# A change to a kernel

A Trainium2 kernel in raw Bass. Each change is traced through the code before it is run; then its result is given, and at the end why.

## The inputs

From the reference program:

~~~python
D_MODEL = 1024
BATCH = 1
SEQ = 512
DEPTH = 2
DEC_BATCH = 1
DEC_SEQ = 512
PAST_LEN = 128
N_MIXERS = 2
RMS_EPS = 1e-6
NEG_BIG = -1e30
A_GROUPS = ((128, 1), (512, 4), (2048, 16))
A_HEADS = 8
A_HEAD_DIM = 128
A_GROUP_WIDTH = A_HEADS * A_HEAD_DIM
A_BRANCH = A_GROUP_WIDTH
A_IN = len(A_GROUPS) * 3 * A_GROUP_WIDTH + A_BRANCH
ALIBI_MAX_EXP = 8.0
B_HEADS = 16
B_NOPE = 64
B_ROPE = 32
B_V = 64
B_Q_LORA = 384
B_KV_LORA = 256
B_BRANCH = B_HEADS * B_V
B_IN = B_Q_LORA + B_KV_LORA + B_ROPE + B_BRANCH
ROPE_THETA = 10000.0
Q_BLOCK = 128
kernel_name = "hybrid_dilated_mla_encoder"
_drawn_inputs = setup_inputs
def setup_inputs(seed: int = 0) -> dict:
    key = jax.random.key(seed)
    ks = jax.random.split(key, 13)
    n_a = (DEPTH + 1) // 2
    n_b = DEPTH // 2
    f32 = jnp.float32
    def nrm(k, shape, scale):
        return jax.random.normal(k, shape, f32) * scale
    return {
        "x_prompt": nrm(ks[0], (BATCH, SEQ, D_MODEL), 1.0),
        "x_sample": nrm(ks[1], (DEC_BATCH, DEC_SEQ, D_MODEL), 1.0),
        "norm_g": 1.0 + nrm(ks[2], (DEPTH, D_MODEL), 0.01),
        "a_w_in": nrm(ks[3], (n_a, D_MODEL, A_IN), D_MODEL ** -0.5),
        "a_w_out": nrm(ks[4], (n_a, A_BRANCH, D_MODEL), A_BRANCH ** -0.5),
        "b_w_in": nrm(ks[5], (n_b, D_MODEL, B_IN), D_MODEL ** -0.5),
        "b_q_norm_g": 1.0 + nrm(ks[6], (n_b, B_Q_LORA), 0.01),
        "b_w_q_up": nrm(ks[7], (n_b, B_Q_LORA, B_HEADS * (B_NOPE + B_ROPE)), B_Q_LORA ** -0.5),
        "b_kv_norm_g": 1.0 + nrm(ks[8], (n_b, B_KV_LORA), 0.01),
        "b_w_kv_up": nrm(ks[9], (n_b, B_KV_LORA, B_HEADS * (B_NOPE + B_V)), B_KV_LORA ** -0.5),
        "b_w_out": nrm(ks[10], (n_b, B_BRANCH, D_MODEL), B_BRANCH ** -0.5),
        "final_norm_g": 1.0 + nrm(ks[11], (D_MODEL,), 0.01),
    }
def setup_inputs(seed=0):
    import zlib
    import numpy as np
    out = dict(_drawn_inputs(seed))
    spreads = {}
    factors = {'norm_g': 8.0, 'b_q_norm_g': 8.0, 'b_kv_norm_g': 8.0, 'final_norm_g': 5.65}
    for name, (base, spread) in spreads.items():
        noise = np.random.default_rng([zlib.crc32(name.encode()), seed]).standard_normal(out[name].shape)
        drawn = base * np.exp(spread * noise) if base else spread * noise
        out[name] = __import__('jax').numpy.asarray(drawn.astype(out[name].dtype))
    for name, factor in factors.items():
        out[name] = (out[name] * factor).astype(out[name].dtype)
    return out
~~~

## The kernel

This version passes the check below. Parts that the changes do not touch are left out, as marked.

~~~python
from contextlib import ExitStack
import concourse.bass as bass
from concourse import mybir
F32 = mybir.dt.float32
F32R = mybir.dt.float32r
ALU = mybir.AluOpType
ACT = mybir.ActivationFunctionType
AX = mybir.AxisListType
P = 128
D = 1024
KT = D // P
S = 512
NB = 2
QT = S // P
NT = NB * QT
# ... lines 16 to 20 left out
HI, LO = 0, 1
SPLIT_PRODUCT = ((HI, HI), (HI, LO), (LO, HI))
# ... lines 23 to 35 left out
SUM_OF = {"s3": ("a11", "a21", ALU.subtract), "s1": ("a21", "a22", ALU.add), "s2": ("s1", "a11", ALU.subtract),
          "s4": ("a12", "s2", ALU.subtract)}
BY_VECTOR = ("a11", "s2", "a12")
KH = KT // 2
# ... lines 40 to 137 left out
    after = {"p1": [("fetch", 0)], "p6": [("fetch", 1)], "p2": [("fetch", 2), ("fetch", 7)],
             "p7": [("fetch", 3), ("half", 0), ("group", 0)], "p5": [("fetch", 4), ("half", 1), ("group", 1)],
             "p4": [("fetch", 5)], "p3": []}
# ... lines 141 to 193 left out
def chunk_major(v, ps, other=None):
# ... lines 195 to 203 left out
def stage_a(nc, io, X, after, ident, minus_half, x_loaded, x_at):
    with ExitStack() as ctx:
        def sb(name, shape, dt=F32):
            return ctx.enter_context(nc.sbuf_tensor(name, shape, dt))
        def sem(name):
            return ctx.enter_context(nc.semaphore(name))
# ... lines 210 to 223 left out
        low, w_low = (over(f"w_low{n}", at["w_low"], [P, 7, KH * P], dt) for n, dt in (("", F32R), ("_raw", F32)))
# ... lines 225 to 249 left out
        bank = [ctx.enter_context(nc.psum_tensor(f"bankA{i}", [P, S], F32)) for i in range(8)]
        x_ps, y_ps, z_ps = bank[0:3]
        sum_ps, turn_ps, o_ps = bank[3:5], bank[5:7], bank[7]
# ... lines 253 to 305 left out
        def rows(half, b, j):
# ... lines 307 to 313 left out
        def group(u, part, width=KH * S):
# ... lines 315 to 331 left out
        def _(sp):
# ... lines 333 to 396 left out
        def _(pool):
# ... lines 398 to 401 left out
            def mix(w):
# ... lines 403 to 411 left out
                one, two, op = SUM_OF[w]
# ... lines 413 to 423 left out
            def take(h, r, c):
# ... lines 425 to 428 left out
                if r == 0 and c == "c12":
                    hi, _ = block_major(hi, src)
# ... lines 431 to 469 left out
        def _(act):
# ... lines 471 to 548 left out
            def weigh_probs(h, b):
                act.wait_ge(scattered, h + 1)
                for g in range(2):
                    for t in range(QT):
                        scale = wt_blk[:, b, t:t + 1] if g == 0 else wt[:, 1, b, t:t + 1]
# ... lines 554 to 622 left out
        def _(dve):
# ... lines 624 to 627 left out
            def scale(i, cols):
# ... lines 629 to 650 left out
            def mix(h, r, w):
# ... lines 652 to 665 left out
                one, two, op = SUM_OF[w]
                dve.tensor_tensor(raw(w), raw(one), raw(two), op).then_inc(mixed, 1)
            def combine(h, r, c):
                p = {"u2": "p6", "u3": "p7", "c22": "p5", "c21": "p4", "c12": "p3"}[c]
                dve.wait_ge(product_done, product_no(h, r, p) + 1)
                if c == "u2":
# ... lines 672 to 678 left out
                    dst, ps, add = part2, y_ps, part1
                elif c == "u3":
                    dst, ps, add = part3, y_ps, part1
                elif c == "c22":
                    dve.wait_ge(combined, combined_no(h, r, "u3") + 1)
                    dst, ps, add = part3, z_ps, part3
                elif c == "c21":
                    dst, ps, add = part1, y_ps, part1
                else:
                    dve.wait_ge(combined, combined_no(h, r, "u2") + 1)
                    dst, ps, add = part2, z_ps, part2
                dst, ps, add = dst[:, :], ps[:, :], add[:, :]
# ... lines 691 to 701 left out
            def first_output(h, r):
                dve.wait_ge(qk_hi, high_no(h, r, "c11") + 1)
                hi, lo, ps = qk[HI][:, 0, 0, :], qk[LO][:, 0, 0, :], x_ps[:, :]
                if r == 0:
                    hi, _ = block_major(hi, ps)
# ... lines 707 to 713 left out
            def edge_scores(rows, slot):
                for i, t in enumerate((0, QT - 1)):
                    half = rows[:, t, i * P:(i + 1) * P].rearrange("p (s j w) -> p s j w", s=2, j=QT)
                    at = 2 * P * (2 * i) + i * P
                    add = bias[:, at:at + P].rearrange("p (s j w) -> p s j w", s=2, j=QT)
                    ps = sum_ps[slot][:, 2 * P * i:2 * P * (i + 1)].rearrange("p (j g w) -> p g j w", g=4, w=16)
                    dve.tensor_tensor(half, ps[:, 0:4:3], add, ALU.add)
            def inner_scores(rows, slot):
                dst = rows.rearrange("p t (h k) -> p (t h) k", h=2)[:, 1:7:5].rearrange("p t (j w) -> p t j w", j=QT)
                add = bias[:, :].rearrange("p (t k) -> p t k", k=P)[:, 1:5:3].rearrange("p t (j w) -> p t j w", j=QT)
                ps = sum_ps[slot][:].rearrange("p (t j u) -> p t j u", t=2, j=QT)[:, :, :, 16:48]
                return dst, add, ps
            def block_scores(h, n):
# ... lines 727 to 730 left out
                rows = prob[:, 0, b]
# ... lines 732 to 859 left out
        def _(pe):
# ... lines 861 to 1046 left out
B_NOPE, B_ROPE, B_V = 64, 32, 64
B_QK = B_NOPE + B_ROPE
B_SCALE = float(B_QK) ** -0.5
# ... lines 1050 to 1052 left out
def stage_b_in(nc, io, X, after, ident, minus_half, keep):
    cT, kT, gateT = keep["cT"], keep["kT"], keep["gateT"]
    with ExitStack() as ctx:
        def sb(name, shape, dt=F32):
            return ctx.enter_context(nc.sbuf_tensor(name, shape, dt))
        def sem(name):
            return ctx.enter_context(nc.semaphore(name))
        hT = [sb(f"hTb{s}", [P, KT, NB * S], F32R) for s in "hl"]
        w = [sb(f"wb{s}", [P, KT * (CKV + B_ROPE) + KT * P], F32R) for s in "hl"]
# ... lines 1062 to 1067 stand in the diff
        gq_col = sb("gq_col", [P, KQ])
        gkv_col = sb("gkv_col", [P, KKV])
        rope_tab = sb("rope_tab", [P, 2, QT, B_ROPE // 2])
        key_rope = scratch[:, 7 * D:8 * D].rearrange("p (i c) -> p i c", i=NT)
        spare = raw[:, KT * (CKV + B_ROPE):]
        rot = spare[:, 0:4 * QT * B_ROPE // 2].rearrange("p (m j c) -> p m j c", m=4, j=QT)
        kr_raw = spare[:, 4 * QT * B_ROPE // 2:4 * QT * B_ROPE // 2 + NT * B_ROPE].rearrange("p (i c) -> p i c", i=NT)
        ss, ms, rstd = after["ss"], after["ms"], after["rstd"]
        stat = sb("stat", [P, 3, 2, NT])
        bank, ring_done = keep["bank"], keep["ring_done"]
        proj_ps, turn_ps = bank[0:4], bank[4:8]
# ... lines 1079 to 1126 left out
        def _(sp):
# ... lines 1128 to 1137 left out
            sp.dma_start(keep["raw_kv"][:, :], io["b_w_kv"][0]).then_inc(next_loaded, 16)
# ... lines 1139 to 1152 left out
        def _(pool):
# ... lines 1154 to 1167 left out
            for g in range(2, KT):
                pool.wait_ge(g_hi, g + 1)
                pool.tensor_tensor(gw_all(LO, g), gateT[:, GATES[g], :], gw_all(HI, g),
                                   ALU.subtract).then_inc(g_split_next, 1)
                if g == 4:
                    for n, (raw_first, cols) in enumerate(((keep["raw_q"], first_q), (keep["raw_kv"], first_kv))):
                        pool.wait_ge(first_hi, n + 1)
                        pool.tensor_tensor(w[LO][:, cols], raw_first[:, :], w[HI][:, cols],
                                           ALU.subtract).then_inc(first_split, 1)
            part = rope[B_NOPE:B_QK]
            pool.wait_ge(rope_parts, 1)
            pool.tensor_tensor(part[:, 0], part[:, 0], part[:, 1], ALU.add).then_inc(rope_sum, 1)
            pool.wait_ge(rope_sum, 1)
        @block.scalar
        def _(act):
            def split_w(c, k):
                act.wait_ge(raw_loaded, 16 * (c + 1))
                cols = slice(k * widths[c], (k + 1) * widths[c])
                act.activation(w[HI][:, cols], raw[:, cols], ACT.Copy).then_inc(w_hi, 1)
            def turn(n, dst, scale=None):
                act.wait_ge(turned, n + 1)
                if scale is None:
                    act.activation(dst, turn_ps[n % 4][:, :], ACT.Copy).then_inc(turn_hi, 1)
                else:
                    act.activation(dst, turn_ps[n % 4][:, :], ACT.Copy, scale=scale).then_inc(turn_hi, 1)
# ... lines 1193 to 1203 left out
            def split_gate(g):
# ... lines 1205 to 1209 left out
                act.activation(gw_all(HI, g), gateT[:, GATES[g], :], ACT.Copy).then_inc(g_hi, 1)
# ... lines 1211 to 1235 left out
                for b in range(NB):
                    for k in range(ktiles[c]):
                        if c or b:
                            latent_turn(c, b, k)
# ... lines 1240 to 1247 stand in the diff
                    act.wait_ge(gate_done, 2 * n + b + 1)
                    act.activation(gateT[:, GATES[n], b * S:(b + 1) * S], proj_ps[(2 * n + b) % 4][:, :], ACT.Exp,
                                   scale=-1.0).then_inc(gate_exp, 1)
                if n + 2 < KT:
                    split_gate(n + 2)
                if n == 2:
                    act.wait_ge(next_loaded, 32)
                    act.activation(w[HI][:, first_q], keep["raw_q"][:, :], ACT.Copy).then_inc(first_hi, 1)
                    act.activation(w[HI][:, first_kv], keep["raw_kv"][:, :], ACT.Copy).then_inc(first_hi, 1)
        @block.vector
        def _(dve):
            def rate(b):
                cols = slice(b * QT, (b + 1) * QT)
                dve.tensor_scalar(ms[:, cols], ss[:, cols], 1.0 / D, RMS_EPS, ALU.mult, ALU.add).then_inc(mean_ready, 1)
            def scale(b, c):
# ... lines 1263 to 1269 left out
            def split_w(c, k):
                cols = slice(k * widths[c], (k + 1) * widths[c])
                dve.wait_ge(w_hi, c * KT + k + 1)
                dve.tensor_tensor(w[LO][:, cols], raw[:, cols], w[HI][:, cols], ALU.subtract).then_inc(w_split, 1)
            def turn(n, hi, lo, scale):
                dve.wait_ge(turn_hi, n + 1)
                dve.scalar_tensor_tensor(lo, turn_ps[n % 4][:, :], scale, hi, ALU.mult,
                                         ALU.subtract).then_inc(turn_taken, 1)
# ... lines 1278 to 1280 left out
            def normalize(c, i):
                n, cols = c * NT + i, (CQ, CKV)[c]
                dve.wait_ge(lat_squared, n + 1)
                dve.tensor_scalar(stat[:, 1, c, i:i + 1], stat[:, 0, c, i:i + 1], 1.0 / cols, RMS_EPS,
                                  ALU.mult, ALU.add).then_inc(lat_mean, 1)
# ... lines 1286 to 1294 left out
            def split_gate(g):
                dve.wait_ge(g_hi, g + 1)
                dve.tensor_tensor(gw_all(LO, g), gateT[:, GATES[g], :], gw_all(HI, g), ALU.subtract).then_inc(g_split, 1)
# ... lines 1298 to 1329 left out
            for b in range(NB):
# ... lines 1331 to 1340 left out
                dve.tensor_tensor(dst[:, :, B_NOPE:B_NOPE + half], rot[:, 0], rot[:, 1], ALU.subtract)
                dve.tensor_tensor(dst[:, :, B_NOPE + half:B_QK], rot[:, 2], rot[:, 3], ALU.add).then_inc(rope_done, 1)
            for c in range(2):
                for b in range(NB):
                    for k in range(ktiles[c]):
                        if c or b:
                            latent_turn(c, b, k)
# ... lines 1348 to 1356 stand in the diff
                    m = 2 * n + b
                    g = gateT[:, GATES[n], b * S:(b + 1) * S]
                    dve.wait_ge(gate_exp, m + 1)
                    dve.tensor_scalar(g, g, 1.0, None, ALU.add).then_inc(gate_step, 1)
# ... lines 1361 to 1365 left out
            dve.wait_ge(ring_done, 1)
# ... lines 1367 to 1370 left out
        def _(pe):
# ... lines 1372 to 1437 left out
            def first_up(ps, ktiles, at, latent_T, b):
# ... lines 1439 to 1445 left out
                ins.then_inc(ring_done, 1)
# ... lines 1447 to 1453 left out
UNITS = ((0, 0), (0, 1), (1, 0), (1, 1))
ORDER = [
    ("q_up", 0, 0), ("fold", -2), ("k_up", 0), ("turn", -1, 0), ("rope", 0, 0), ("q_up", 0, 1), ("y", -4),
    ("turn", -1, 1), ("k_up", 1), ("v_up", 0), ("rope", 0, 1), ("y", -3), ("y", -2), ("score", 0, 0),
    ("weigh", -1, 0), ("score", 0, 1), ("turn", -1, 2), ("score", 0, 2), ("exp", 0, 0), ("v_turn", 0),
    ("weigh", -1, 1), ("exp", 0, 1), ("score", 0, 3), ("norm", 0, 0), ("turn", -1, 3), ("score", 1, 0),
    ("exp", 0, 2), ("norm", 0, 1), ("exp", 0, 3), ("exp", 1, 0), ("norm", 0, 2), ("score", 1, 1), ("norm", 0, 3),
# ... lines 1461 to 1469 stand in the diff
    ("turn", 2, 0), ("exp", 3, 0), ("out", 12), ("turn", 2, 1), ("score", 3, 1), ("out", 13), ("weigh", 2, 0),
    ("split_out", 0), ("norm", 3, 0), ("turn", 2, 2), ("score", 3, 2), ("exp", 3, 1), ("weigh", 2, 1),
    ("turn", 2, 3), ("norm", 3, 1), ("score", 3, 3), ("out", 14), ("exp", 3, 2), ("norm", 3, 2), ("weigh", 2, 2),
    ("exp", 3, 3), ("out", 15), ("split_out", 1), ("weigh", 2, 3), ("norm", 3, 3),
]
FIRST = [
    ("q_up", 0, 0), ("k_up", 0), ("rope", 0, 0), ("q_up", 0, 1), ("k_up", 1), ("v_up", 0), ("score", 0, 0),
    ("v_turn", 0), ("rope", 0, 1), ("score", 0, 1), ("exp", 0, 0), ("score", 0, 2), ("exp", 0, 1), ("norm", 0, 0),
    ("score", 0, 3), ("exp", 0, 2), ("v_up", 1), ("norm", 0, 1), ("score", 1, 0), ("exp", 0, 3), ("norm", 0, 2),
# ... lines 1479 to 1523 left out
RING = 5
EARLY = [("q_up", 0, 0), ("k_up", 0), ("q_up", 0, 1), ("k_up", 1), ("v_up", 0)]
USERS = ("k_up", "q_up", "v_up", "score", "out", "own")
# ... lines 1527 to 1529 left out
def places(banks, kinds):
    first, each, last = ([s for s in steps if s[0] in kinds]
                         for steps in (steps_b(False, True), steps_b(True, True), FINAL))
    assert len(each) % banks == 0
    def place(p, step):
# ... lines 1535 to 1539 left out
        before = len(range(slot, len(first), banks)) - len(each) // banks + n // banks
        return p * len(each) + (len(first) - len(each) + n), slot, p * (len(each) // banks) + before
    return place
ring = places(RING, USERS)
turning = places(2, TURNERS)
def stage_b_heads(nc, io, X, ident, minus_half, keep):
    cT, kT, gateT = keep["cT"], keep["kT"], keep["gateT"]
    with ExitStack() as ctx:
        def sb(name, shape, dt=F32):
# ... lines 1549 to 1555 stand in the diff
        pT = [sb(f"pTb{s}", [P, 2, S], F32R) for s in "hl"]
        o_low = sb("o_low", [P, S])
        y = sb("yb", [P, NB, S])
# ... lines 1559 to 1565 stand in the diff
        wo = [sb(f"wo{s}", [P, D], F32R) for s in "hl"]
        negmax = sb("negmaxb", [P, 4, QT])
        total = sb("total", [P, 4, QT])
        inv = sb("inv", [P, 4, QT])
# ... lines 1570 to 1572 left out
        bank = keep["bank"][4:8] + keep["bank"][0:4]
        ring_ps, turn_ps, o_ps = bank[0:RING], bank[5:7], bank[7]
        q_loaded, kv_loaded, o_loaded = sem("q_loaded"), sem("kv_loaded"), sem("o_loaded")
        q_w_hi, kv_w_hi, o_w_hi = sem("q_w_hi"), sem("kv_w_hi"), sem("o_w_hi")
# ... lines 1577 to 1583 stand in the diff
        turned, turn_hi, turn_taken = sem("turnedb"), sem("turnb_hi"), sem("turnb_taken")
        o_done, o_copied, o_taken = sem("ob_done"), sem("o_copied"), sem("o_taken")
        y_ready, y_hi, y_split = sem("yb_ready"), sem("yb_hi"), sem("yb_split")
        g_loaded, squared, mean_ready = sem("f_g_loaded"), sem("f_squared"), sem("f_mean_ready")
# ... lines 1588 to 1601 left out
        def _(sp):
# ... lines 1603 to 1630 left out
        def _(pool):
            def split(w, raw, hi, ready, n, cols):
                pool.wait_ge(hi, n)
                pool.tensor_tensor(w[LO][:, cols], raw, w[HI][:, cols], ALU.subtract).then_inc(ready, 1)
                pool.wait_ge(ready, n)
            def body(p, steps):
                first = isinstance(p, int) and p == 0
                for s in steps:
# ... lines 1639 to 1645 left out
                    elif s[0] == "q_up" and not (first and s == EARLY[0]):
                        hd, b = s[1:]
                        n = unit(p, 2 * hd + b)
                        part = rope[b][B_NOPE:B_QK]
                        pool.wait_ge(rope_parts, n + 1)
                        pool.tensor_tensor(part[:, 0], part[:, 0], part[:, 1], ALU.add).then_inc(rope_sum, 1)
                        pool.wait_ge(rope_sum, n + 1)
                    elif s[0] == "rope":
                        hd, b = s[1:]
# ... lines 1655 to 1661 stand in the diff
                            split(wkv, raw_kv[:, :], kv_w_hi, kv_w_split, 1, slice(0, KKV * 2 * P))
                    elif s[0] == "norm" and s[2] < QT - 1:
                        u, t = s[1:]
                        n = unit(p, u) * (QT - 1) + t
                        tile = prob[:, u % 2, t, :]
                        pool.wait_ge(inv_ready, unit(p, u) * QT + t + 1)
                        pool.tensor_tensor(tile, tile, inv[:, u, t:t + 1].to_broadcast([P, S]),
                                           ALU.mult).then_inc(prob_ready, 1)
                        pool.wait_ge(prob_ready, n + 1)
                    elif s[0] == "fold" and not by_vector(p, s[1]):
                        n = unit(p, s[1])
                        hd, b = UNITS[s[1] % 4]
                        rows = slice(hd * B_V, (hd + 1) * B_V)
# ... lines 1675 to 1677 left out
                        pool.tensor_tensor(y[rows, b, :], y[rows, b, :], g, ALU.mult).then_inc(y_ready, 1)
                        pool.wait_ge(y_ready, n + 1)
                    elif s[0] == "y" and not by_vector(p, s[1]):
                        n = unit(p, s[1])
                        hd, b = UNITS[s[1] % 4]
                        rows = slice(hd * B_V, (hd + 1) * B_V)
                        pool.wait_ge(y_hi, n + 1)
                        pool.tensor_tensor(yT[LO][rows, b, :], y[rows, b, :], yT[HI][rows, b, :],
                                           ALU.subtract).then_inc(y_split, 1)
# ... lines 1687 to 1695 left out
        def _(act):
            def split(w, raw, loaded, hi, n, cols):
                if loaded is not None:
                    act.wait_ge(loaded[0], loaded[1] * 16)
                act.activation(w[HI][:, cols], raw, ACT.Copy).then_inc(hi, 1)
            def body(p, steps):
                for s in steps:
                    if s[0] in USERS:
                        n, slot, _ = ring(p, s)
                        ps = ring_ps[slot]
                    if s[0] == "split_kv":
                        act.wait_ge(ring_done, ring(p, LAST_KV)[0] + 1)
                        split(wkv, raw_kv[:, :], (kv_loaded, p + 1), kv_w_hi, p + 2, slice(0, KKV * 2 * P))
                    elif s[0] == "split_q":
                        act.wait_ge(ring_done, ring(p, LAST_Q)[0] + 1)
                        split(wq, raw_q[:, :], (q_loaded, p + 1), q_w_hi, p + 2, slice(0, KQ * 2 * P))
                    elif s[0] == "split_out":
                        if not (isinstance(p, int) and p == 0):
                            act.wait_ge(ring_done, ring(p, ("out", (s[1] + 1) * NT - 1))[0] + 1)
                        split(wo, raw_o[:, :], (o_loaded, 2 * p + s[1] + 1), o_w_hi, 2 * p + s[1] + 1,
# ... lines 1716 to 1737 stand in the diff
                        act.wait_ge(ring_done, n + 1)
                        act.activation(vT[:, b, :], ps[:, :], ACT.Copy).then_inc(ring_taken[slot], 1)
                    elif s[0] == "v_turn":
                        b = s[1]
                        n, bank, _ = turning(p, s)
                        act.wait_ge(turned, n + 1)
                        act.activation(v[:, b, :, :, 0:B_V].rearrange("p t h c -> p (t h) c"),
                                       turn_ps[bank][:].rearrange("p (a c) -> p a c", c=B_V),
                                       ACT.Copy).then_inc(turn_hi, 1)
                    elif s[0] == "exp":
                        u, t = s[1:]
                        _, slot, _ = ring(p, ("score", u, t))
                        ps = ring_ps[slot]
                        act.wait_ge(negmax_ready, unit(p, u) * QT + t + 1)
                        act.activation(prob[:, u % 2, t, :], ps[:, :], ACT.Exp, bias=negmax[:, u, t:t + 1],
                                       accum_out=total[:, u, t:t + 1]).then_inc(ring_taken[slot], 1)
                    elif s[0] == "norm" and s[2] == QT - 1:
# ... lines 1755 to 1757 left out
                        act.activation(tile, tile, ACT.Copy, scale=inv[:, u, t:t + 1]).then_inc(last_prob_ready, 1)
                    elif s[0] == "turn":
                        u, kb = s[1:]
                        act.wait_ge(turned, turning(p, s)[0] + 1)
                        act.activation(pT[HI][:, kb % 2, :], turn_ps[turning(p, s)[1]][:, :], ACT.Copy).then_inc(turn_hi, 1)
                    elif s[0] == "fold":
                        N = unit(p, s[1])
                        hd, b = UNITS[s[1] % 4]
                        rows = slice(hd * B_V, (hd + 1) * B_V)
                        act.wait_ge(o_done, N + 1)
                        act.activation(o_low[0:B_V, :], o_ps[B_V:2 * B_V, :], ACT.Copy).then_inc(o_copied, 1)
                    elif s[0] == "y":
                        N = unit(p, s[1])
                        hd, b = UNITS[s[1] % 4]
                        rows = slice(hd * B_V, (hd + 1) * B_V)
                        act.wait_ge(y_ready, N + 1)
                        if at_end(p) and s[1] >= 0:
                            act.wait_ge(ring_done, ring(p, ("out", NT + (b + 1) * QT - 1))[0] + 1)
                        act.activation(yT[HI][rows, b, :], y[rows, b, :], ACT.Copy).then_inc(y_hi, 1)
                    elif s[0] == "square":
                        i = s[1]
                        _, slot, used = ring(p, ("own", NT + i))
                        act.wait_ge(ring_taken[slot], used + 1)
# ... lines 1781 to 1787 left out
        def _(dve):
            def body(p, steps):
                for s in steps:
                    if s[0] in USERS:
                        n, slot, used = ring(p, s)
                        ps = ring_ps[slot]
                    if s[0] == "k_up":
                        b = s[1]
# ... lines 1796 to 1801 stand in the diff
                        hd, b = s[1:]
                        N = unit(p, 2 * hd + b)
                        dve.wait_ge(ring_done, n + 1)
                        if not (isinstance(p, int) and p == 0 and hd == 0):
                            dve.wait_ge(rope_split, N - 1)
                        if not (isinstance(p, int) and p == 0 and s == EARLY[0]):
                            dve.tensor_tensor(rope[b][B_NOPE:B_QK, 0, :], ps[B_NOPE:B_QK, :], table[B_NOPE:B_QK, :],
                                              ALU.mult)
# ... lines 1810 to 1816 stand in the diff
                        b = s[1]
                        n, bank, _ = turning(p, s)
                        dve.wait_ge(turn_hi, n + 1)
                        dve.tensor_tensor(v[:, b, :, :, B_V:2 * B_V].rearrange("p t h c -> p (t h) c"),
                                          turn_ps[bank][:].rearrange("p (a c) -> p a c", c=B_V),
                                          v[:, b, :, :, 0:B_V].rearrange("p t h c -> p (t h) c"),
                                          ALU.subtract).then_inc(turn_taken, 1)
                    elif s[0] == "score":
                        u, t = s[1:]
                        dve.wait_ge(ring_done, n + 1)
                        dve.tensor_reduce(negmax[:, u, t:t + 1], ps[:, :], AX.X, ALU.max,
                                          negate=True).then_inc(negmax_ready, 1)
                        if isinstance(p, int) and p == 0 and s == ("score", 0, 3):
                            dve.wait_ge(q_w_hi, 1)
                            dve.tensor_tensor(wq[LO][:, :], raw_q[:, :], wq[HI][:, :],
                                              ALU.subtract).then_inc(q_w_split, 1)
                    elif s[0] == "norm":
                        u, t = s[1:]
                        _, slot, used = ring(p, ("score", u, t))
                        dve.wait_ge(ring_taken[slot], used + 1)
                        dve.reciprocal(inv[:, u, t:t + 1], total[:, u, t:t + 1]).then_inc(inv_ready, 1)
                    elif s[0] == "turn":
                        u, kb = s[1:]
                        dve.wait_ge(turn_hi, turning(p, s)[0] + 1)
                        dve.tensor_tensor(pT[LO][:, kb % 2, :], turn_ps[turning(p, s)[1]][:, :], pT[HI][:, kb % 2, :],
                                          ALU.subtract).then_inc(turn_taken, 1)
                    elif s[0] == "fold":
                        N = unit(p, s[1])
                        hd, b = UNITS[s[1] % 4]
                        rows = slice(hd * B_V, (hd + 1) * B_V)
                        dve.wait_ge(o_copied, N + 1)
                        dve.tensor_tensor(y[rows, b, :], o_ps[0:B_V, :], o_low[0:B_V, :], ALU.add).then_inc(o_taken, 1)
# ... lines 1849 to 1854 left out
                    elif s[0] == "y" and by_vector(p, s[1]):
                        N = unit(p, s[1])
                        hd, b = UNITS[s[1] % 4]
                        rows = slice(hd * B_V, (hd + 1) * B_V)
# ... lines 1859 to 1861 left out
                        dve.tensor_tensor(yT[LO][rows, b, :], y[rows, b, :], yT[HI][rows, b, :],
                                          ALU.subtract).then_inc(y_split, 1)
                    elif s[0] in ("out", "own"):
                        half, i = divmod(s[1], NT)
                        cols = slice(half * HALF, (half + 1) * HALF)
                        dve.wait_ge(ring_done, n + 1)
                        dve.tensor_tensor(X[:, i, cols], ps[:, :], X[:, i, cols], ALU.add).then_inc(ring_taken[slot], 1)
                    elif s[0] == "rate":
                        cols = slice(s[1], s[2])
                        dve.wait_ge(squared, s[2])
                        dve.tensor_scalar(ms[:, cols], ss[:, cols], 1.0 / D, RMS_EPS, ALU.mult,
                                          ALU.add).then_inc(mean_ready, 1)
# ... lines 1874 to 1882 left out
        def _(pe):
            def free_turning(p, s):
                n, _, used = turning(p, s)
                if not (isinstance(p, int) and p == 0 and used == 0):
                    pe.wait_ge(turn_taken, n - 1)
            def body(p, steps):
                first = isinstance(p, int) and p == 0
                for s in steps:
# ... lines 1891 to 1894 left out
                    if s[0] in USERS:
                        n, slot, used = ring(p, s)
                        ps = ring_ps[slot]
                        if not (first and used == 0):
                            pe.wait_ge(ring_taken[slot], used)
                    if s[0] == "k_up":
# ... lines 1901 to 1907 left out
                        ins.then_inc(ring_done, 1)
                    elif s[0] == "q_up":
                        hd, b = s[1:]
# ... lines 1911 to 1916 left out
                        ins.then_inc(ring_done, 1)
                    elif s[0] == "v_up":
                        b = s[1]
                        for k in range(KKV):
                            for m, (a, z) in enumerate(SPLIT_PRODUCT):
                                ins = pe.matmul(ps[:, :], wkv[a][:, k * 2 * P + P:(k + 1) * 2 * P],
                                                cT[1][z][:, k, b * S:(b + 1) * S],
                                                start=(k == 0 and m == 0), stop=(k == KKV - 1 and m == 2))
                        ins.then_inc(ring_done, 1)
                    elif s[0] == "score":
                        u, t = s[1:]
# ... lines 1928 to 1943 stand in the diff
                        if kb == 0:
                            pe.wait_ge(prob_ready, (unit(p, u) + 1) * (QT - 1))
                            pe.wait_ge(last_prob_ready, unit(p, u) + 1)
                        bank = turning(p, s)[1]
                        for t in range(QT):
                            ins = pe.transpose(turn_ps[bank][:, t * P:(t + 1) * P],
                                               prob[:, u % 2, t, kb * P:(kb + 1) * P], ident[:, :])
                        ins.then_inc(turned, 1)
                    elif s[0] == "v_turn":
                        b = s[1]
                        free_turning(p, s)
                        _, slot, used = ring(p, ("v_up", b))
                        pe.wait_ge(ring_taken[slot], used + 1)
                        bank = turning(p, s)[1]
# ... lines 1958 to 1961 left out
                    elif s[0] == "weigh":
                        u, kb = s[1:]
                        N = unit(p, u)
                        hd, b = UNITS[u % 4]
# ... lines 1966 to 1973 left out
                    elif s[0] in ("out", "own"):
# ... lines 1975 to 1984 left out
                        ins.then_inc(ring_done, 1)
# ... lines 1986 to 1990 left out
def constants(nc, io, X, ident, minus_half, x_loaded):
    with nc.semaphore("filled") as filled, nc.Block() as block:
        @block.sync
        def _(sp):
# ... lines 1995 to 1997 left out
        def _(pool):
            pool.memset(minus_half[:, :], -0.5).then_inc(filled, 1)
            pool.memset(ident[:, :], 0.0).then_inc(filled, 1)
# ... lines 2001 to 2004 left out
def build(nc, io):
    with ExitStack() as ctx:
        x_at = -(-nc.sbuf_base // 32) * 32
        X = ctx.enter_context(nc.sbuf_tensor("X", [P, NT, D], F32))
        ident = ctx.enter_context(nc.sbuf_tensor("ident", [P, P], F32))
        minus_half = ctx.enter_context(nc.sbuf_tensor("minus_half", [P, NT], F32))
        after = {n: ctx.enter_context(nc.sbuf_tensor(f"row_{n}", [P, NT], F32)) for n in ("ss", "ms", "rstd")}
        x_loaded = [ctx.enter_context(nc.semaphore(f"x_loaded{i}")) for i in range(NT)]
        io["y_heads"] = nc.dram_tensor("y_heads", (A_HEADS, NB, P, S), F32, kind="Internal").ap()
        constants(nc, io, X, ident, minus_half, x_loaded)
        stage_a(nc, io, X, after, ident, minus_half, x_loaded, x_at)
# ... lines 2016 to 2022 stand in the diff
                "bank": [inner.enter_context(nc.psum_tensor(f"bankB{i}", [P, S], F32)) for i in range(8)],
# ... lines 2024 to 2033 stand in the diff
    import numpy as np
    slopes = (2.0 ** (-8.0 * np.arange(1, 25) / 24)).astype(np.float32).reshape(3, A_HEADS).astype(np.float64)
    grid = np.arange(S).reshape(P, QT).T.reshape(-1)
# ... lines 2037 to 2110 left out
~~~

## The check

Each version is built for the chip and then run in the instruction-level simulator with its race detector on. The run must end, and the outputs must be finite and agree with the reference within bounds. A version can fail by a data race, a semaphore race, a deadlock, NaN or inf, wrong values, a read of memory that it has not written, or a refusal by the build. The simulator fills memory that was never written with NaN and refuses most reads of bytes that still belong to an earlier tile.

## Change 1, to the kernel above

~~~diff
--- before.py
+++ after.py
@@ -1062,6 +1062,7 @@
         scratch = gateT[:].rearrange("p m t -> p (m t)")
         scaled_x = scratch[:, 0:QT * D].rearrange("p (j d) -> p j d", j=QT)
         early, rope_parts, rope_sum = keep["rope_table"], keep["rope_parts"], keep["rope_sum"]
+        rope_low = keep["rope_low"]
         rope, table = early[:, 0:2 * S].rearrange("p (a t) -> p a t", a=2), early[:, 2 * S:3 * S]
         raw = scratch[:, QT * D:QT * D + KT * CQ]
         g_col = sb("gb_col", [P, KT])
@@ -1240,8 +1241,9 @@
             for b in range(NB):
                 n = TR + b
                 act.wait_ge(turned, n + 1)
-                for par in range(2):
-                    ins = act.activation(kT[HI][B_NOPE:B_QK, par, b, :], turn_ps[n % 4][B_NOPE:B_QK, :], ACT.Copy)
+                for rows in (slice(B_NOPE, B_QK), slice(B_QK, P)):
+                    for par in range(2):
+                        ins = act.activation(kT[LO][rows, par, b, :], turn_ps[n % 4][B_NOPE:B_QK, :], ACT.Copy)
                 ins.then_inc(turn_hi, 1)
             for n in range(KT):
                 for b in range(NB):
@@ -1348,9 +1350,10 @@
             for b in range(NB):
                 n = TR + b
                 dve.wait_ge(turn_hi, n + 1)
-                for par in range(2):
-                    ins = dve.tensor_tensor(kT[LO][B_NOPE:B_QK, par, b, :], turn_ps[n % 4][B_NOPE:B_QK, :],
-                                            kT[HI][B_NOPE:B_QK, par, b, :], ALU.subtract)
+                for group in range(2):
+                    low = rope_low[group * B_ROPE:(group + 1) * B_ROPE, b, :]
+                    ins = dve.tensor_tensor(low, turn_ps[n % 4][B_NOPE:B_QK, :],
+                                            kT[LO][B_NOPE:B_QK, 0, b, :], ALU.subtract)
                 ins.then_inc(turn_taken, 1)
             for n in range(KT):
                 for b in range(NB):
@@ -1461,9 +1464,9 @@
     ("norm", 1, 0), ("weigh", -1, 2), ("q_up", 1, 0), ("weigh", -1, 3), ("fold", -1), ("q_up", 1, 1), ("exp", 1, 1),
     ("out", 0), ("turn", 0, 0), ("v_up", 1), ("out", 1), ("turn", 0, 1), ("score", 1, 2), ("rope", 1, 0), ("out", 2),
     ("v_turn", 1), ("weigh", 0, 0), ("score", 1, 3), ("y", -1), ("turn", 0, 2), ("exp", 1, 2), ("weigh", 0, 1),
-    ("out", 3), ("turn", 0, 3), ("norm", 1, 1), ("score", 2, 0), ("weigh", 0, 2), ("out", 4), ("norm", 1, 2),
-    ("weigh", 0, 3), ("split_kv",), ("exp", 1, 3), ("exp", 2, 0), ("rope", 1, 1), ("norm", 1, 3), ("out", 5),
-    ("out", 6), ("score", 2, 1), ("fold", 0), ("score", 2, 2), ("turn", 1, 0), ("turn", 1, 1), ("score", 2, 3),
+    ("out", 3), ("turn", 0, 3), ("norm", 1, 1), ("weigh", 0, 2), ("out", 4), ("norm", 1, 2),
+    ("weigh", 0, 3), ("split_kv",), ("exp", 1, 3), ("rope", 1, 1), ("norm", 1, 3), ("out", 5),
+    ("score", 2, 0), ("out", 6), ("score", 2, 1), ("exp", 2, 0), ("fold", 0), ("score", 2, 2), ("turn", 1, 0), ("turn", 1, 1), ("score", 2, 3),
     ("norm", 2, 0), ("exp", 2, 1), ("out", 7), ("exp", 2, 2), ("out", 8), ("norm", 2, 1), ("weigh", 1, 0),
     ("turn", 1, 2), ("weigh", 1, 1), ("exp", 2, 3), ("norm", 2, 2), ("turn", 1, 3), ("split_q",), ("norm", 2, 3),
     ("out", 9), ("out", 10), ("out", 11), ("weigh", 1, 2), ("score", 3, 0), ("weigh", 1, 3), ("fold", 1),
@@ -1549,7 +1552,8 @@
             return ctx.enter_context(nc.sbuf_tensor(name, shape, dt))
         def sem(name):
             return ctx.enter_context(nc.semaphore(name))
-        qT = [sb(f"qT{s}", [P, 2, NB, S], F32R) for s in "hl"]
+        q_both = sb("qT", [P, 2, 2, NB, S], F32R)
+        qT = [q_both[:, n] for n in (HI, LO)]
         v = sb("v", [P, NB, QT, 2, 2 * B_V], F32R)
         vT = sb("vTb", [P, NB, S])
         prob = sb("probb", [P, 2, QT, S])
@@ -1559,7 +1563,10 @@
         yT = [sb(f"yTb{s}", [P, NB, S], F32R) for s in "hl"]
         rope_table, rope_parts, rope_sum = keep["rope_table"], keep["rope_parts"], keep["rope_sum"]
         table = rope_table[:, 2 * S:3 * S]
+        rope_at = -(-nc.sbuf_base // 32) * 32
         rope = [rope_table[:, 0:2 * S].rearrange("p (a t) -> p a t", a=2), sb("rope", [P, 2, S])]
+        rope_low = keep["rope_low"]
+        apart = nc.alloc_sbuf_tensor_at("apart", [P, 2 * NB, 2 * P], F32R, offset=rope_at)
         raw_q, raw_kv, raw_o = keep["raw_q"], keep["raw_kv"], sb("raw_o", [P, HALF])
         wq = [sb(f"wq{s}", [P, KQ * 2 * P], F32R) for s in "hl"]
         wkv = [sb(f"wkv{s}", [P, KKV * 2 * P], F32R) for s in "hl"]
@@ -1577,7 +1584,7 @@
         q_w_split, kv_w_split, o_w_split = sem("q_w_split"), sem("kv_w_split"), sem("o_w_split")
         ring_done = keep["ring_done"]
         ring_taken = [sem(f"ring_taken{i}") for i in range(RING)]
-        k_hi, q_hi = sem("k_hi"), sem("q_hi")
+        k_hi, k_twice, q_hi = sem("k_hi"), sem("k_twice"), sem("q_hi")
         rope_hi, rope_split = sem("rope_hi"), sem("rope_split")
         negmax_ready, inv_ready = sem("negmaxb_ready"), sem("inv_ready")
         prob_ready, last_prob_ready = sem("probb_ready"), sem("last_prob_ready")
@@ -1655,7 +1662,10 @@
                         n = unit(p, 2 * hd + b)
                         rows = slice(B_NOPE, B_QK)
                         pool.wait_ge(rope_hi, n + 1)
-                        pool.tensor_tensor(qT[LO][rows, hd, b, :], rope[b][rows, 0, :], qT[HI][rows, hd, b, :],
+                        even = qT[HI][rows, hd, b, :].rearrange("p (n two t) -> p n two t", two=2, t=P)[:, :, 0]
+                        pool.tensor_tensor(apart[B_ROPE:2 * B_ROPE, 2 * hd + b].rearrange("p (n t) -> p n t", t=P), even, even,
+                                           ALU.max)
+                        pool.tensor_tensor(qT[HI][B_QK:P, hd, b, :], rope[b][rows, 0, :], qT[HI][rows, hd, b, :],
                                            ALU.subtract).then_inc(rope_split, 1)
                         pool.wait_ge(rope_split, n + 1)
                         if first and s == ("rope", 0, 1):
@@ -1716,22 +1726,25 @@
                               slice(s[1] * HALF, (s[1] + 1) * HALF))
                     elif s[0] == "k_up":
                         act.wait_ge(ring_done, n + 1)
-                        for hd in range(2):
-                            ins = act.activation(kT[HI][0:B_NOPE, hd, s[1], :],
-                                                 ps[hd * B_NOPE:(hd + 1) * B_NOPE, :], ACT.Copy)
-                        ins.then_inc(k_hi, 1)
+                        for signal, rows in ((k_hi, slice(0, B_NOPE)), (k_twice, slice(B_NOPE, 2 * B_NOPE))):
+                            for hd in range(2):
+                                ins = act.activation(kT[HI][rows, hd, s[1], :],
+                                                     ps[hd * B_NOPE:(hd + 1) * B_NOPE, :], ACT.Copy)
+                            ins.then_inc(signal, 1)
                         if isinstance(p, int) and p == 0 and s == ("k_up", 1):
                             split(wkv, raw_kv[:, :], None, kv_w_hi, 1, slice(0, KKV * 2 * P))
                             split(wq, raw_q[:, :], None, q_w_hi, 1, slice(0, KQ * 2 * P))
                     elif s[0] == "q_up":
                         hd, b = s[1:]
                         act.wait_ge(ring_done, n + 1)
-                        act.activation(qT[HI][0:B_NOPE, hd, b, :], ps[0:B_NOPE, :], ACT.Copy,
-                                       scale=B_SCALE).then_inc(q_hi, 1)
+                        twice = ps[0:B_NOPE, :].rearrange("p (o t) -> p o t", o=1).to_broadcast([B_NOPE, 2, S])
+                        act.activation(q_both[0:B_NOPE, :, hd, b, :], twice, ACT.Copy, scale=B_SCALE).then_inc(q_hi, 1)
                     elif s[0] == "rope":
                         hd, b = s[1:]
                         act.wait_ge(rope_sum, unit(p, 2 * hd + b) + 1)
-                        act.activation(qT[HI][B_NOPE:B_QK, hd, b, :], rope[b][B_NOPE:B_QK, 0, :],
+                        act.activation(qT[HI][B_NOPE:B_QK, hd, b, :], rope[b][B_NOPE:B_QK, 0, :], ACT.Copy)
+                        odd = rope[b][B_NOPE:B_QK, 0, :].rearrange("p (n two t) -> p n two t", two=2, t=P)[:, :, 1]
+                        act.activation(apart[0:B_ROPE, 2 * hd + b].rearrange("p (n t) -> p n t", t=P), odd,
                                        ACT.Copy).then_inc(rope_hi, 1)
                     elif s[0] == "v_up":
                         b = s[1]
@@ -1796,6 +1809,7 @@
                         dve.wait_ge(k_hi, p * 2 + b + 1)
                         dve.tensor_tensor(kT[LO][0:B_NOPE, 0, b, :], ps[0:B_NOPE, :], kT[HI][0:B_NOPE, 0, b, :],
                                           ALU.subtract)
+                        dve.wait_ge(k_twice, p * 2 + b + 1)
                         dve.tensor_tensor(kT[LO][0:B_NOPE, 1, b, :], ps[B_NOPE:2 * B_NOPE, :],
                                           kT[HI][0:B_NOPE, 1, b, :], ALU.subtract).then_inc(ring_taken[slot], 1)
                     elif s[0] == "q_up":
@@ -1810,7 +1824,7 @@
                             dve.tensor_tensor(rope[b][B_NOPE:B_QK, 1, :], ps[B_QK:P, :], table[B_QK:P, :],
                                               ALU.mult).then_inc(rope_parts, 1)
                         dve.wait_ge(q_hi, N + 1)
-                        dve.scalar_tensor_tensor(qT[LO][0:B_NOPE, hd, b, :], ps[0:B_NOPE, :], B_SCALE,
+                        dve.scalar_tensor_tensor(qT[LO][B_NOPE:2 * B_NOPE, hd, b, :], ps[0:B_NOPE, :], B_SCALE,
                                                  qT[HI][0:B_NOPE, hd, b, :], ALU.mult,
                                                  ALU.subtract).then_inc(ring_taken[slot], 1)
                     elif s[0] == "v_turn":
@@ -1928,16 +1942,25 @@
                         hd, b = UNITS[u]
                         if t == 0:
                             pe.wait_ge(rope_split, unit(p, u) + 1)
-                        for m, (a, z) in enumerate(SPLIT_PRODUCT):
-                            if t == 0 and z == LO:
-                                _, k_slot, k_used = ring(p, ("k_up", b))
-                                pe.wait_ge(ring_taken[k_slot], k_used + 1)
-                            if t == 0 and a == LO:
-                                _, q_slot, q_used = ring(p, ("q_up", hd, b))
-                                pe.wait_ge(ring_taken[q_slot], q_used + 1)
-                            ins = pe.matmul(ps[:, :], qT[a][0:B_QK, hd, b, t * P:(t + 1) * P], kT[z][0:B_QK, hd, b, :],
-                                            start=(m == 0), stop=(m == 2))
-                        ins.then_inc(ring_done, 1)
+                        tile = slice(t * P, (t + 1) * P)
+                        if t % 2 == 0:
+                            _, odd_slot, odd_used = ring(p, ("score", u, t + 1))
+                            if not (first and odd_used == 0):
+                                pe.wait_ge(ring_taken[odd_slot], odd_used)
+                            part = slice(t // 2 * P, (t // 2 + 1) * P)
+                            for group, bank in enumerate((ring_ps[odd_slot], ps)):
+                                rows = slice(group * B_ROPE, (group + 1) * B_ROPE)
+                                pe.matmul(bank[:, :], apart[rows, 2 * hd + b, part], rope_low[rows, b, :],
+                                          start=True, stop=False)
+                        if t == 0:
+                            _, k_slot, k_used = ring(p, ("k_up", b))
+                            pe.wait_ge(ring_taken[k_slot], k_used + 1)
+                        pe.matmul(ps[:, :], qT[HI][:, hd, b, tile], kT[LO][:, hd, b, :], start=False, stop=False)
+                        if t == 0:
+                            _, q_slot, q_used = ring(p, ("q_up", hd, b))
+                            pe.wait_ge(ring_taken[q_slot], q_used + 1)
+                        pe.matmul(ps[:, :], qT[LO][:, hd, b, tile], kT[HI][:, hd, b, :], start=False,
+                                  stop=True).then_inc(ring_done, 1)
                     elif s[0] == "turn":
                         u, kb = s[1:]
                         free_turning(p, s)
@@ -2016,7 +2039,9 @@
         with ExitStack() as inner:
             def sb(name, shape, dt):
                 return inner.enter_context(nc.sbuf_tensor(name, shape, dt))
+            table_at = -(-nc.sbuf_base // 32) * 32
             keep = {
+                "rope_table": sb("rope_table", [P, 3 * S], F32),
                 "cT": [[sb(f"c{n}T{s}", [P, kt, NB * S], F32R) for s in "hl"] for n, kt in (("q", KQ), ("kv", KKV))],
                 "kT": [sb(f"kT{s}", [P, 2, NB, S], F32R) for s in "hl"],
                 "gateT": sb("gateT", [P, B_PAIRS, NB * S], F32),
@@ -2024,10 +2049,10 @@
                 "ring_done": inner.enter_context(nc.semaphore("ring_done")),
                 "rope_parts": inner.enter_context(nc.semaphore("rope_parts")),
                 "rope_sum": inner.enter_context(nc.semaphore("rope_sum")),
-                "rope_table": sb("rope_table", [P, 3 * S], F32),
                 "raw_kv": sb("raw_kv", [P, KKV * 2 * P], F32),
                 "raw_q": sb("raw_q", [P, KQ * 2 * P], F32),
             }
+            keep["rope_low"] = nc.alloc_sbuf_tensor_at("rope_low", [P, NB, S], F32R, offset=table_at)
             stage_b_in(nc, io, X, after, ident, minus_half, keep)
             stage_b_heads(nc, io, X, ident, minus_half, keep)
 def _alibi():
~~~

### Trace

1. The diff, hunk by hunk.
 - 1062: imports `rope_low`.
 - 1240: ACT copies the turned k rope into `kT[LO]` rows 64:96 and 96:128, both parities, instead of `kT[HI]` rows 64:96.
 - 1348: DVE writes the k rope remainder into `rope_low` rows 0:32 and 32:64.
 - 1461: ORDER moves `("score", 2, 0)` after `("out", 5)` and `("exp", 2, 0)` after `("score", 2, 1)`.
 - 1549, 1559: `q_both` holds both qT halves; `apart` is placed over `rope`.
 - 1577: new semaphore `k_twice`.
 - 1655: Pool writes `apart` rows 32:64 and `qT[HI]` rows 96:128.
 - 1716: ACT writes `kT[HI]` on 128 rows, `q_both` rows 0:64 twice, `apart` rows 0:32.
 - 1796, 1810: DVE waits `k_twice`; the q remainder goes to `qT[LO]` rows 64:128.
 - 1928: PE runs two K=32 matmuls on even t, then two K=128 matmuls per score.
 - 2016, 2024: `rope_table` is allocated first, with `rope_low` over it.

2. Algebra of the score. `qT[HI]` rows are q-nope hi, q-rope hi, q-rope lo; `kT[LO]` rows are k-nope lo, k-rope hi, k-rope hi. Their product is qn_hi·kn_lo + qr_hi·kr_hi + qr_lo·kr_hi. `qT[LO]` is qn_hi, qn_lo and `kT[HI]` is kn_hi twice, giving qn_hi·kn_hi + qn_lo·kn_hi. What remains of SPLIT_PRODUCT is qr_hi·kr_lo, the `apart`·`rope_low` product. Six terms were needed and six are present. The removed scale on rope hi is no loss: the old rope copy had none either.

3. Is `apart` indexed consistently? ACT stores tiles `[:, :, 1]` (t = 1, 3) in rows 0:32; Pool stores t = 0, 2 in rows 32:64. PE pairs group 0 (rows 0:32) with `ring_ps[odd_slot]` and group 1 with `ps`. At t=0 part is 0:128, giving tiles 1 and 0; at t=2 part is 128:256, giving tiles 3 and 2. Both row groups of `rope_low` hold the same remainder. Correct.

4. Do the overlays collide? `rope_low` is 2·512·4 = 4096 bytes at `table_at`, the first 2*S columns of `rope_table`, on rows 0:64. Printed uses of those columns are rows 64:96 (`rope[b][B_NOPE:B_QK, ...]`); the table is in columns 2S:3S. `apart` is 4·256·4 = 4096 bytes, the size of `rope` [P, 2, S], on rows 0:64, against `rope[1]` rows 64:96. The list literal allocates `sb("rope")` directly after `rope_at` is computed, and `rope_table` is the first dict entry after `table_at`. In the printed uses the rows are disjoint, so nothing there is overwritten.

5. Are all 128 rows written before PE reads them? `kT[LO]` 64:128 comes from stage_b_in for both `par` and both b; 0:64 from DVE in k_up. `kT[HI]` comes from four ACT copies per k_up. `qT[HI]` 0:64 comes from q_up, 64:96 from ACT rope, 96:128 from Pool. `qT[LO]` 0:64 comes from the broadcast copy, 64:128 from DVE. No gap and so no NaN.

6. Order of the rope data. ACT writes `qT[HI]` 64:96, then `apart` with `then_inc(rope_hi, 1)`; the Trainium skill's PSUM page states that the ScalarE queue is strict FIFO. Pool waits `rope_hi`, writes `apart` and then the remainder with `rope_split`, then waits `rope_split`. The two Pool instructions share inputs but neither reads the other's output. PE waits `rope_split` at t == 0. If one Q7 core ran ahead on the second Pool instruction, that instruction's completion still needs every core, and each core has done its own share of the first. Closed.

7. Order of k and q. PE waits `ring_taken[k_slot]` before the `kT[LO]` matmul. That increment is on the second DVE subtract, after `k_twice`, so all four ACT copies are done. The q wait precedes the `qT[LO]` matmul; DVE increments it after `q_hi`, which covers ACT's doubled copy. `qT[HI]` 0:64 precedes ACT's rope step in queue order, and hence `rope_split`. On rewriting in a later pass, ACT and DVE first wait (DVE in k_up through `k_hi`, which ACT raises) for `ring_done` of the new k_up or q_up, which PE issues after the older scores; matmuls complete in program order. For `rope[b]`, `dve.wait_ge(rope_split, N - 1)` still holds off its next writer until Pool is done; ACT's odd read precedes `rope_hi`.

8. Operand legality. Row starts are 0, 32, 64, 96; the lengths fit (32 rows at 32, 32 at 96, 64 at 64). Paired DVE inputs: `turn_ps` and `kT[LO]` both at 64; `ps` and `qT[HI]` both at 0. Pool's pairs are both at 64, in SBUF. The K=32 matmuls have M=128 and N=512, one bank each, and go to different banks, so their different row tiles do not share one. The broadcast ACT input has shape [64, 2, 512], matching the output. No printed rule refuses these.

9. Does the odd bank opened early belong to someone else? Ring indices in the new ORDER: q00 0, k0 1, q01 2, k1 3, v0 4, scores (0,0..3) 5-8, (1,0) 9, (1,1) 10, q10 11, q11 12, out0 13, v1 14, out1 15, (1,2) 16, out2 17, (1,3) 18, out3-5 19-21, (2,0) 22, out6 23, (2,1) 24, (2,2) 25, (2,3) 26, out7-11 27-31, (3,0) 32, out12 33, (3,1) 34, out13 35, (3,2) 36, (3,3) 37, out14 38, out15 39. Forty, divisible by RING=5. Even-to-odd distances are 1 or 2, below 5, so no other step uses the odd slot between. The old order had a distance of 4 for (2,0).

10. Can the early odd wait deadlock? Previous owners: (0,0) needs k0; (0,2) needs k1; (1,0) needs (0,0), freed by `exp 0,0`; (1,2) needs out0; (2,0) needs out3; (2,2) needs out5; (3,0) needs out9; (3,2) needs (3,0), freed by `exp 3,0`. Each releasing step precedes the even score in ORDER. `exp 2,0` now follows (2,1), but slot index 22 is next used at 27, after it. In FIRST, printed (0,0) has odd index 6, whose owner k0 is released by its DVE step. The tail of FIRST is left out.

11. PSUM accumulation: `start=True` opens each bank once; the later matmuls have `start=False`, and `ring_done` is only on the last. The `ring_done` count per score stays one. `bank`, `rows` and `part` are rebound before each later printed use.

12. PSUM in k_up. ACT order: `ps` 0:64, `ps` 64:128 (k_hi), then `ps` 0:64 and 64:128 again (k_twice). DVE after `k_hi` reads `ps[0:B_NOPE, :]` while ACT's third copy reads the same rows. Nothing orders these two reads. The PSUM page counts ScalarE-read against VectorE-read on one bank and quadrant as a collision on the chip. The old code raised `k_hi` after every ACT read. Neither access writes these bytes, so values cannot change by order; ACT's third copy writes `kT[HI]` 64:128, which DVE's first subtract does not read. As a memory race it closes; as a bank conflict it stays open, depending on whether the detector counts two reads.

13. Weighing. Data flow, coverage of written rows, slots and waits all close. The riskiest new access is the early write into the odd ring bank, closed by `pe.wait_ge(ring_taken[odd_slot], odd_used)` and, in ORDER, distances of at most 2. The one remaining exposure is the read-read overlap of step 12, a possible B. With no conflicting write to order, a pass is the likelier forecast.

Verdict before the run: it passes the check (chance of passing: 66 in 100).

### Result

The version was refused by the build.

~~~text
AssertionError: tensor_tensor on nc.gpsimd: max with in0 dt.float32r, in1 dt.float32r and out dt.float32r has no Pool-engine datapath: with a floating-point out the Pool engine runs only pow, or add, subtract and mult on floating-point inputs (neuron-cc: NCC_IBIR766 "the Pool engine only supports pow/add/subtract/mult for float TensorTensor", or NCC_IXCG966 / NCC_IXCG083 when in0 is a 32- or 64-bit integer); use nc.vector.tensor_tensor
  line 1637, in stage_b_heads: @block.gpsimd
  line 1704, in _: run(body)(pool)
  line 1602, in go: body(0, steps_b(False, True))
  line 1666, in body: pool.tensor_tensor(apart[B_ROPE:2 * B_ROPE, 2 * hd + b].rearrange("p (n t) -> p n t", t=P), even, even,
~~~

## Trying a fix

The message refuses `pool.tensor_tensor` with `max`, `even` as both inputs and `apart` as output, all float32r: on floating-point data the Pool engine runs only pow, add, subtract and mult. Line 1666 is the `ALU.max` instruction that the change added under `("rope", hd, b)`; there the maximum of a value with itself served as a copy of tiles 0 and 2 of `qT[HI]` rows 64:96 into `apart` rows 32:64. A repair has to supply the same rounded values in those rows, before PE passes `rope_split`, by an operation its engine has. ACT already makes this kind of copy for tiles 1 and 3, from `rope[b]`. It can write both groups and raise `rope_hi` after the last. Pool keeps its subtract, which waits for `rope_hi`, so `rope_split` still covers everything. No other printed Pool instruction uses a forbidden operation.

~~~diff
--- before.py
+++ after.py
@@ -1663,7 +1663,4 @@
                         rows = slice(B_NOPE, B_QK)
                         pool.wait_ge(rope_hi, n + 1)
-                        even = qT[HI][rows, hd, b, :].rearrange("p (n two t) -> p n two t", two=2, t=P)[:, :, 0]
-                        pool.tensor_tensor(apart[B_ROPE:2 * B_ROPE, 2 * hd + b].rearrange("p (n t) -> p n t", t=P), even, even,
-                                           ALU.max)
                         pool.tensor_tensor(qT[HI][B_QK:P, hd, b, :], rope[b][rows, 0, :], qT[HI][rows, hd, b, :],
                                            ALU.subtract).then_inc(rope_split, 1)
@@ -1744,7 +1741,10 @@
                         act.wait_ge(rope_sum, unit(p, 2 * hd + b) + 1)
                         act.activation(qT[HI][B_NOPE:B_QK, hd, b, :], rope[b][B_NOPE:B_QK, 0, :], ACT.Copy)
-                        odd = rope[b][B_NOPE:B_QK, 0, :].rearrange("p (n two t) -> p n two t", two=2, t=P)[:, :, 1]
-                        act.activation(apart[0:B_ROPE, 2 * hd + b].rearrange("p (n t) -> p n t", t=P), odd,
-                                       ACT.Copy).then_inc(rope_hi, 1)
+                        pairs = rope[b][B_NOPE:B_QK, 0, :].rearrange("p (n two t) -> p n two t", two=2, t=P)
+                        for group in range(2):
+                            part = apart[group * B_ROPE:(group + 1) * B_ROPE, 2 * hd + b]
+                            ins = act.activation(part.rearrange("p (n t) -> p n t", t=P), pairs[:, :, 1 - group],
+                                                 ACT.Copy)
+                        ins.then_inc(rope_hi, 1)
                     elif s[0] == "v_up":
                         b = s[1]
~~~

Group 0 receives tiles 1 and 3, group 1 tiles 0 and 2, as PE expects, and `rope_hi` still rises once per step. ACT reaches its writes after waiting for the new `q_up`, which PE issues after the older scores, so reuse of `apart` is ordered. The build stopped in Pool's block, so faults in the ACT, DVE and PE blocks may have been hidden: the broadcast copy, the K=32 matmuls, and the shared reads of `ps` in `k_up` are the main risks. Chance of passing: 70 in 100.

The patched version failed with a data race.

~~~text
PsumBankConflict: PSUM bank conflict (core 0): DVE READ(bankB5) and the earlier Activation READ(bankB5) both use PSUM bank 5, partitions 0-31, and nothing orders them: the earlier instruction is Activation instruction #1118 and engine DVE is only synchronized with Activation instructions through #1117. Two engines may not access one 2048-byte PSUM bank within the same 32-partition quadrant at the same time, reads included and whether or not their bytes overlap (here partitions 0-63 on Activation and 0-63 on DVE): the bank is one single-ported RAM per partition and the hardware does not arbitrate. On trn2 the NEFF runs to completion and NRT reports TRAINIUM_NC_ERROR_TYPE_PSUM_COLLISION (NRT_EXEC_COMPLETED_WITH_ERR, code 1004), a colliding read can return corrupted data and a colliding Activation or DVE write is mostly dropped; measured for every pairing of a PE write, an Activation read or write and a DVE read or write in one block, clean across quadrants and across banks. Order the two with a semaphore wait, or put them on different banks. (neuron-cc's scheduler fences such pairs, in
~~~

### A second try, on top of the first

The refusal of `max` is gone, and a second fault that it hid now shows: the first patch touched no read of `bankB5`. That bank is `ring_ps[1]`, the slot of `("k_up", 0)`. Both reads named cover partitions 0-63. ACT raises `k_hi` after its second copy, then reads `ps[0:B_NOPE, :]` again, in its third copy, for `kT[HI]` rows 64:128. DVE, released by `k_hi` alone, reads the same rows for the first subtract; it is synchronized through #1117, while #1118 is that third copy. The change set this off by splitting the signal, as step 12 of the trace feared. A repair can hold DVE's first read until ACT's last read of the bank. Moving the `k_twice` wait above the first subtract does so for every `k_up`, since ACT raises it after its fourth copy. The message is cut after "fences such pairs, in".

~~~diff
--- before.py
+++ after.py
@@ -1808,7 +1808,7 @@
                         b = s[1]
                         dve.wait_ge(k_hi, p * 2 + b + 1)
+                        dve.wait_ge(k_twice, p * 2 + b + 1)
                         dve.tensor_tensor(kT[LO][0:B_NOPE, 0, b, :], ps[0:B_NOPE, :], kT[HI][0:B_NOPE, 0, b, :],
                                           ALU.subtract)
-                        dve.wait_ge(k_twice, p * 2 + b + 1)
                         dve.tensor_tensor(kT[LO][0:B_NOPE, 1, b, :], ps[B_NOPE:2 * B_NOPE, :],
                                           kT[HI][0:B_NOPE, 1, b, :], ALU.subtract).then_inc(ring_taken[slot], 1)
~~~

DVE now reads the bank only after all four ACT copies, and ACT waits for nothing of DVE between `k_hi` and `k_twice`, so no cycle arises and the counts stay one per `k_up`. In `q_up`, DVE's rope reads use other quadrants than ACT's copy, and its remainder waits for `q_hi`. The build now succeeds; what remains unproven is the simulated part after this point, chiefly the K=32 matmuls into two banks and the overlays with left-out uses. Chance of passing: 78 in 100.

The patched version passed the check.

The run confirms both repairs together, in the simulator and not on a chip. The message names no line of the kernel. That `bankB5` is the slot of `("k_up", 0)` rests on the left-out body of `place`, but the printed reads of partitions 0-63 in `k_up` fit the message. The last patch cures the bank conflict. It gives up the overlap of DVE's first subtract with ACT's later copies, makes the `k_hi` wait redundant at this place, and also waits for the fourth copy, which reads other quadrants. Ordering ACT's copies by head instead, with `k_hi` after both copies of `ps[0:B_NOPE, :]`, would likely keep part of that overlap; no run tested it.

## Why change 1 failed

By the build's message, Pool's float `tensor_tensor` runs only pow, add, subtract and mult. Before the change, the printed Pool arithmetic used subtract, add and mult, so nothing there met this rule.

The second fault has another rule, from the Trainium skill's PSUM page: two engines may not use one bank in the same 32-partition quadrant at the same time, two reads included. Before the change `k_hi` rose after the last of ACT's reads, and that one wait kept DVE off the bank.

On a chip. The build refuses this version, so no program exists and nothing reaches a chip.

The trace in hindsight. Step 8 went wrong. It treated Pool's pairs as checked by partitions and memory alone ("Pool's pairs are both at 64, in SBUF") and closed with "No printed rule refuses these", although the operation and its dtype were never examined. Step 6 likewise looked at this instruction only for order. The cue was there: every other printed `pool.tensor_tensor` uses `ALU.subtract`, `ALU.add` or `ALU.mult`.

Step 12 found the second fault, lines and rule alike, and then discounted it because neither access writes. That does not protect the values: on a chip colliding reads can return wrong data. Step 13 then called the overlap "the one remaining exposure" and still forecast a pass. The first patched version ran into exactly this overlap. A conflict that a trace finds unordered has to decide its verdict.

Step 2 also speaks of a "removed scale" on rope hi. The diff removes none there; this had no part in either failure.

To carry over. When a change adds a Pool `tensor_tensor`, check its ALU operation together with the operand dtypes, besides partitions and memory: a floating-point out allows only pow, or add, subtract and mult on floating-point inputs, so a floating-point copy written as `max` of a tile with itself is refused. When a change raises a semaphore earlier, look for PSUM reads that now come after it: two engines' reads of one bank and quadrant need an order too.
